# A change to a kernel

A Trainium2 kernel in Tile. Each change is traced through the code before it is run; then its result is given, and at the end why.

## The inputs

From the reference program:

~~~python
D_MODEL = 1024
BATCH = 1
SEQ = 1024
DEPTH = 2
CTX_LEN = 256
GRID_W = 64
D_MIX = D_MODEL
EPS = 1e-6
A_HEADS = 4
A_DK = 128
A_DV = 128
A_QK_WIDTH = A_HEADS * A_DK
A_WIDTH = A_HEADS * A_DV
A_CONV = 5
A_CHUNK = 64
B_HEADS = 4
B_NOPE = 64
B_ROPE = 32
B_V = 64
B_Q_LORA = 192
B_KV_LORA = 128
B_WIDTH = B_HEADS * B_V
B_QBLOCK = 128
ROPE_THETA = 10000.0
C_WIDTH = D_MIX - A_WIDTH - B_WIDTH
C_CONV = 3
IN_SIZES = (A_QK_WIDTH, A_QK_WIDTH, A_WIDTH, A_WIDTH, 2 * A_HEADS, 2 * A_HEADS,
            B_Q_LORA, B_KV_LORA + B_ROPE, B_WIDTH,
            C_WIDTH, C_WIDTH, C_WIDTH, C_WIDTH)
N_IN = sum(IN_SIZES)
kernel_name = "hybrid_parallel_heads_dit_block"
F32 = jnp.float32
_drawn_inputs = setup_inputs
def setup_inputs(seed: int = 0) -> dict:
    key = jax.random.key(seed)
    ks = jax.random.split(key, 20)
    nrm = lambda k, shape, s: jax.random.normal(k, shape, F32) * s
    x = nrm(ks[0], (BATCH, SEQ, D_MODEL), 1.0)
    c = nrm(ks[1], (BATCH, D_MODEL), 1.0)
    ctx = nrm(ks[2], (BATCH, CTX_LEN, D_MODEL), 1.0)
    c_ctx = nrm(ks[3], (D_MODEL,), 1.0)
    w_ada = nrm(ks[4], (DEPTH, D_MODEL, 3 * D_MODEL), 0.5 * D_MODEL ** -0.5)
    b_ada = nrm(ks[5], (DEPTH, 3 * D_MODEL), 0.02)
    norm_g = 1.0 + nrm(ks[6], (DEPTH, D_MODEL), 0.1)
    w_in = nrm(ks[7], (DEPTH, D_MODEL, N_IN), D_MODEL ** -0.5)
    gdn_conv = nrm(ks[8], (DEPTH, A_CONV, 2 * A_QK_WIDTH + A_WIDTH), A_CONV ** -0.5)
    gdn_a_log = jnp.log(jax.random.uniform(ks[9], (DEPTH, 2, A_HEADS), F32, 1.0, 16.0))
    dt = jnp.exp(jax.random.uniform(ks[10], (DEPTH, 2, A_HEADS), F32, math.log(1e-3), math.log(1e-1)))
    gdn_dt_bias = dt + jnp.log(-jnp.expm1(-dt))
    gdn_norm_g = 1.0 + nrm(ks[11], (DEPTH, A_DV), 0.1)
    mla_q_norm_g = 1.0 + nrm(ks[12], (DEPTH, B_Q_LORA), 0.1)
    mla_w_qb = nrm(ks[13], (DEPTH, B_Q_LORA, B_HEADS * (B_NOPE + B_ROPE)), B_Q_LORA ** -0.5)
    mla_kv_norm_g = 1.0 + nrm(ks[14], (DEPTH, B_KV_LORA), 0.1)
    mla_w_kvb = nrm(ks[15], (DEPTH, B_KV_LORA, B_HEADS * (B_NOPE + B_V)), B_KV_LORA ** -0.5)
    conv_w = nrm(ks[16], (DEPTH, C_CONV, C_WIDTH), C_CONV ** -0.5)
    w_out = nrm(ks[17], (DEPTH, D_MIX, D_MODEL), D_MIX ** -0.5)
    final_norm_g = 1.0 + nrm(ks[18], (D_MODEL,), 0.1)
    return {"x": x, "c": c, "ctx": ctx, "c_ctx": c_ctx, "w_ada": w_ada, "b_ada": b_ada,
            "norm_g": norm_g, "w_in": w_in, "gdn_conv": gdn_conv, "gdn_a_log": gdn_a_log,
            "gdn_dt_bias": gdn_dt_bias, "gdn_norm_g": gdn_norm_g, "mla_q_norm_g": mla_q_norm_g,
            "mla_w_qb": mla_w_qb, "mla_kv_norm_g": mla_kv_norm_g, "mla_w_kvb": mla_w_kvb,
            "conv_w": conv_w, "w_out": w_out, "final_norm_g": final_norm_g}
def setup_inputs(seed=0):
    import zlib
    import numpy as np
    out = dict(_drawn_inputs(seed))
    spreads = {}
    factors = {'ctx': 4.294,
     'c_ctx': 5.896,
     'gdn_norm_g': 2.864,
     'mla_q_norm_g': 8.0,
     'mla_w_qb': 4.418,
     'mla_kv_norm_g': 8.0}
    for name, (base, spread) in spreads.items():
        noise = np.random.default_rng([zlib.crc32(name.encode()), seed]).standard_normal(out[name].shape)
        drawn = base * np.exp(spread * noise) if base else spread * noise
        out[name] = __import__('jax').numpy.asarray(drawn.astype(out[name].dtype))
    for name, factor in factors.items():
        out[name] = (out[name] * factor).astype(out[name].dtype)
    return out
~~~

## The kernel

This version passes the check below. Parts that the changes do not touch are left out, as marked.

~~~python
from contextlib import ExitStack
import concourse.bass as bass
import concourse.tile as tile
from concourse import mybir
from concourse._compat import with_exitstack
F32 = mybir.dt.float32
F32R = mybir.dt.float32r
ACTF = mybir.ActivationFunctionType
ALU = mybir.AluOpType
AX = mybir.AxisListType
D = 1024
KD = 8
NT = 10
NX = 8
TOK = 1280
# ... lines 16 to 22 stand in the diff
@with_exitstack
def kernel_body(
    ctx: ExitStack,
    tc: tile.TileContext,
    x: bass.AP,
    ctx_in: bass.AP,
    cvec: bass.AP,
    w_ada: bass.AP,
    b_ada: bass.AP,
    vecs: bass.AP,
    w_blk: bass.AP,
    w_ab: bass.AP,
    gdn_a_log: bass.AP,
    gdn_dt_bias: bass.AP,
    mla_w_qb: bass.AP,
    mla_w_kvb: bass.AP,
# ... lines 39 to 44 stand in the diff
    DEPTH = w_ada.shape[0]
    sb = ctx.enter_context(tc.tile_pool(name="sb", bufs=1))
    ps = ctx.enter_context(tc.tile_pool(name="ps", bufs=1, space=bass.MemoryType.PSUM))
    dr = ctx.enter_context(tc.tile_pool(name="dr", bufs=1, space=bass.MemoryType.DRAM))
    BUFS = {"B16": 7, "B4": 2, "W8": 2, "T5": 5, "P4": 4, "P2": 7, "sm": 4, "h5": 2, "br": 1, "st": 8}
    def st(shape, tag, dtype=F32, name=None):
        return sb.tile(shape, dtype, tag=tag, name=name or tag, bufs=BUFS[tag])
    def const(shape, name, dtype=F32):
        return sb.tile(shape, dtype, tag=name, name=name, bufs=1)
    def bank():
        return ps.tile([128, 512], F32, tag="b", name="bank", bufs=8)
    def dram(shape, name):
        return dr.tile(shape, F32, tag=name, name=name, bufs=1)
    V, A, P, T, S = nc.vector, nc.scalar, nc.gpsimd, nc.tensor, nc.sync
    def bc(ap, n):
        return ap.unsqueeze(2).to_broadcast([ap.shape[0], ap.shape[1], n])
    def split(raw, hi, lo, eng=V):
        A.activation(out=hi, in_=raw, func=ACTF.Copy)
        eng.tensor_tensor(out=lo, in0=raw, in1=hi.bitcast(F32), op=ALU.subtract)
    def copy_a(out, in_):
        A.activation(out=out, in_=in_, func=ACTF.Copy)
    def mm3(outp, pairs):
        n = len(pairs)
        for q, (lh, rh) in enumerate(pairs):
            T.matmul(outp, lhsT=lh, rhs=rh, start=q == 0, stop=q == n - 1)
    class Sched:
# ... lines 71 to 73 left out
        def add(self, *gens):
            for g in gens:
                self.lanes.append([self.now, g])
# ... lines 77 to 82 left out
        def tick(self, dt):
            self.now += dt
            for lane in list(self.lanes):
                if lane[0] <= self.now:
                    d = next(lane[1], self)
                    if d is self:
                        self.lanes.remove(lane)
                    else:
                        lane[0] = self.now + (3.0 if d is None else d)
        def until(self, cond):
            n = 0
            while not cond():
                self.tick(1.0)
                n += 1
                assert n < 3000
    sch = Sched()
    class Flags(dict):
        def put(self, key, delay=0.0):
            self[key] = sch.now + delay
        def ok(self, *keys):
            return all(k in self and self[k] <= sch.now for k in keys)
    ccol = st([128, 2, KD], "sm", name="ccol")
    S.dma_start(out=ccol, in_=cvec)
    cst = const([128, C_END], "cst")
    ident = cst[:, C_ID:C_ID + 128]
    cos = cst[:, C_COS:C_COS + 128].rearrange("p (t f) -> p t f", t=8)
    sin = cst[:, C_SIN:C_SIN + 128].rearrange("p (t f) -> p t f", t=8)
    half = const([128, NT], "half")
    P.memset(half, 0.5)
    nhalf = const([128, 4], "nhalf")
    P.memset(nhalf, -0.5)
# ... lines 114 to 120 stand in the diff
    mm_d = dram([NT, 128, 4, 128], "mm_d")
    e_d = dram([NT, 128, 4, 128], "e_d")
    nn_d = dram([NT, 128, 2, 4, 128], "nn_d")
    qk_d = dram([NT, 128, 2, 4, 128], "qk_d")
    o_d = dram([NT, 128, 4, 128], "o_d")
    xs_d = dram([NT, 128, D], "xs_d")
    row_d = dram([3, 80, 128], "row_d")
    mb_d = dram([NT, 4, 128, 32], "mb_d")
    blk_o = dram([3, 2, 4, 4, 128, 32], "blk_o")
    csl = const([128, KD, 32], "csl")
    gt = {nm: const([128, NT, 8], nm) for nm in ("beta", "gc", "negeg", "bco", "bd", "gtot")}
# ... lines 132 to 139 left out
    P.memset(csl, 0.0)
    LY = [dict(A2=const([128, 2, KD], f"A2{l}"), B2=const([128, 2, KD], f"B2{l}"), col=const([128, 102], f"col{l}"),
               gate=dram([2, D], f"gate_d{l}")) for l in range(DEPTH)]
    def vectors(l):
        S.dma_start(out=LY[l]["col"], in_=vecs[l])
    csum = cst[:, C_SUM:C_SUM + 32]
    class Ada:
# ... lines 147 to 156 left out
        def bias(self, q):
# ... lines 158 to 161 left out
        def close(self, third, q, pm, brow=None):
# ... lines 163 to 171 left out
            p3 = pc[:, 0:4].rearrange("p (b t) -> p b t", b=2)
# ... lines 173 to 211 left out
        S.dma_start(out=xt, in_=x_src(l, i))
# ... lines 213 to 216 left out
        A.activation(out=jk, in_=xt, func=ACTF.Square, accum_out=s2)
# ... lines 218 to 222 left out
    def h_tile(l, i, xn, h):
# ... lines 224 to 226 left out
        for q in range(2):
            pt = bank()
# ... lines 229 to 231 left out
            for k in range(4):
                kk = 4 * q + k
                A.activation(out=hm[:, k], in_=pt[:, k * 128:(k + 1) * 128], func=ACTF.Identity,
                             scale=y["A2"][:, t, kk:kk + 1], bias=y["B2"][:, t, kk:kk + 1])
            hi, lo = (w[:, 4 * q:4 * q + 4, off:off + 128] for w in h)
# ... lines 237 to 239 left out
    A.activation(out=csl[:, :, 0:2].rearrange("p k t -> p t k"), in_=ccol, func=ACTF.Silu)
# ... lines 241 to 246 left out
    S.dma_start(out=cst[:, 0:C_UP], in_=cst_in[:, 0:C_UP])
# ... lines 248 to 254 left out
    def load_w(l, c0):
        wr = st([128, KD, 128], "P4", name="wr")
        S.dma_start(out=wr, in_=w_blk[l, (c0 - (O_ZB - O_AB if c0 >= O_ZB else 0)) // 128])
# ... lines 258 to 262 left out
    for l in range(DEPTH):
        last = l == DEPTH - 1
        n_act = NX if last else NT
        col = LY[l]["col"]
        wm, wmf = [], Flags()
        def load_mla(ahead=2):
            wm.extend(st([128, KD, N_AB], "B16", F32R, name=f"wm_{w}") for w in ("hi", "lo"))
            def get(k2):
                wr = st([128, 2, N_AB], "P4", name="wr")
# ... lines 272 to 274 left out
            for k2 in range(4):
                yield 2.0
                kk = slice(2 * k2, 2 * k2 + 2)
# ... lines 278 to 281 left out
        def rope(dst, i, nh):
            x0, x1 = dst[..., 0::2], dst[..., 1::2]
            t = st([128, 4, 4, 16], "sm", name="rt")
            cb = cos[:, i:i + 1, :].to_broadcast([128, nh, 16])
            sb_ = sin[:, i:i + 1, :].to_broadcast([128, nh, 16])
            P.tensor_tensor(t[:, 0, 0:nh], x0, cb, ALU.mult)
            P.tensor_tensor(t[:, 1, 0:nh], x1, sb_, ALU.mult)
            P.tensor_tensor(t[:, 2, 0:nh], x0, sb_, ALU.mult)
            P.tensor_tensor(t[:, 3, 0:nh], x1, cb, ALU.mult)
            P.tensor_tensor(x0, t[:, 0, 0:nh], t[:, 1, 0:nh], ALU.subtract)
            P.tensor_tensor(x1, t[:, 2, 0:nh], t[:, 3, 0:nh], ALU.add)
# ... lines 293 to 312 left out
        def to_rows(src, slot):
            pr = bank()
# ... lines 315 to 364 left out
        class Block:
# ... lines 366 to 370 left out
            def split(self):
                self.w = split_w(self.wr)
            def mm(self, g):
                t0, n = GROUPS[g]
                pb = bank()
# ... lines 376 to 383 left out
        def conv(pad, taps, hi):
            acc = st([128, PADW], "T5", name="acc")
# ... lines 386 to 397 left out
        def conv_block(nm, h):
            n_tok = 1024 if (last and nm == "q") else TOK
            hi = 1026 if n_tok == 1024 else 1286
            base = {"q": 0, "k": 4, "v": 8}[nm] + h
            hold = {}
            def post0(b):
# ... lines 404 to 411 left out
                acc = conv(pad, [t * 12 + base for t in range(5)], hi)
# ... lines 413 to 418 left out
            def src(i):
# ... lines 420 to 423 left out
            def post1(b):
# ... lines 425 to 429 left out
                for g, t0, n, _ in parts(n_tok):
                    pt = bank()
                    i0, m = t0 // 128, n // 128
                    for i in range(m):
                        T.transpose(pt[:, i * 128:(i + 1) * 128], src(i0 + i), ident)
                    p3 = pt[:, 0:n].rearrange("p (i d) -> p i d", i=m)
# ... lines 436 to 448 left out
                if nm == "k" and h == 3:
                    r2 = st([128, 4, NT], "h5", name="r2")
# ... lines 451 to 470 left out
        def z_block(base, j, dst):
            hold = {}
            def post_g(b, g):
                t0, n = GROUPS[g]
# ... lines 475 to 486 left out
        def c_block(j, part):
            hi = 1026 if last else 1286
            def post0(b):
                pr = parts(n_tok_a)
# ... lines 491 to 504 left out
                else:
                    acc = keep["a"]
# ... lines 507 to 538 left out
        def prep_q(i):
# ... lines 540 to 548 left out
            pq = bank()
# ... lines 550 to 555 left out
        def base_inverse(bt, tiles):
            while not prepped.ok("rows", *tiles):
                yield 1.0
            i0 = min(tiles[0], NT - 4) if len(tiles) == 4 else 2
# ... lines 560 to 575 left out
            for k in range(31, 0, -1):
                w = 32 - k
                pr = st([128, 256], "sm", name="pr")
# ... lines 579 to 587 left out
        def merge(i, bt, tl):
# ... lines 589 to 634 left out
            for q, (d, a, e) in enumerate(prs):
                fn = copy_a if q % 2 else (lambda o, n: V.tensor_copy(out=o, in_=n))
# ... lines 637 to 647 left out
            for h in range(4):
                for d in range(2):
                    a, e = 64 * d, 64 * (1 - d)
                    T.matmul(n23[a:a + 64, h, :], lhsT=Z2[e:e + 64, h, :], rhs=N[e:e + 64, d, h, e:e + 64],
                             start=True, stop=True, tile_position=(e, a))
            for d in range(2):
                a, e = 64 * d, 64 * (1 - d)
                copy_a(N[a:a + 64, d, :, e:e + 64], n23[a:a + 64])
# ... lines 656 to 659 left out
        def run_blocks(blocks, hooks):
            n = len(blocks)
            for q in range(n):
# ... lines 663 to 665 left out
                for n_g, (g, _, w, _) in enumerate(parts(b.n_tok)):
# ... lines 667 to 669 left out
                if q + 2 < n:
                    blocks[q + 2].split()
                if q + 3 < n:
                    blocks[q + 3].load()
                if q == n - 2:
                    load_qkv()
                b.post0(b)
# ... lines 677 to 698 stand in the diff
                yield 1.0
# ... lines 700 to 705 stand in the diff
            yield 3.0
            pt = bank()
            T.transpose(pt[:, 0:128], mk[:, 0:128], ident)
            T.transpose(pt[0:32, 128:256], mk[:, 128:160], ident)
            cs = slice(i * 128, (i + 1) * 128)
            copy_a(ckv[0][:, cs], pt[:, 0:128])
            copy_a(pes[64:96, cs], pt[0:32, 128:256])
# ... lines 713 to 747 stand in the diff
        bl += [conv_block("v", h) for h in range(4)]
        bl += [z_block(O_ZA, j, za_d) for j in range(2, 4)] + [z_block(O_ZB, j, zb_d) for j in range(2)]
        todo = [8, 9] * last + [i for i in range(NT) if i < NX or not last]
        def mla_next():
            i = todo.pop(0)
            mla_tile(i)
            sch.tick(3.7)
        def fill(cond):
            while not cond():
                if todo and wmf.ok(0) and hdone.ok(todo[0]):
                    mla_next()
                else:
                    sch.tick(1.0)
                    assert sch.now < 1e4, (l, todo, hdone, wmf)
        free = Flags()
        def adas():
            yield from Ada(l, (2,)).lane()
            if not last:
# ... lines 766 to 822 left out
        S.dma_start(out=dtb[:, 0], in_=gdn_dt_bias[l].rearrange("a b -> (a b)").partition_broadcast(128))
        S.dma_start(out=dtb[:, 1], in_=gdn_a_log[l].rearrange("a b -> (a b)").partition_broadcast(128))
# ... lines 825 to 851 left out
        def start_prep():
            sch.pool([prep(i) for bt in batches for i in bt], 1)
        def start_base():
# ... lines 855 to 857 left out
            sch.add(bases())
        def start_merge():
            todo_m = list(merges)
            def worker(first):
                while todo_m:
                    if first or (len(based) == 3 and free.ok("ada", "q")):
                        yield from todo_m.pop(0)
                    else:
                        yield 1.0
            sch.add(worker(True), worker(False))
        def start_kv():
            sch.pool([kv_lane(i) for i in range(NT)], 3)
        sch.add(gates_())
        if last:
            sch.add(adas())
        run_blocks(bl, {4: start_prep, 5: start_base, 9: start_prep_q, 8: start_merge, 21: start_kv})
        sch.until(lambda: len(kvf) == NT)
        wk, ckv, pes = qkv["wk"], qkv["c"], qkv["pe"]
# ... lines 876 to 882 stand in the diff
            wv = wk[:, :, 256:512]
            mm3(pv[:, 0:256], ((ckv[0][:, cs], wv[:, 0]), (ckv[1][:, cs], wv[:, 0]), (ckv[0][:, cs], wv[:, 1])))
            copy_a(vx[:, i], pv[:, 0:256])
        def k_pair(h0):
            ws = wk[:, :, 64 * h0:64 * h0 + 128]
            for g in (2, 0, 1):
                t0, n = GROUPS[g]
                cs = slice(t0, t0 + n)
                pk = bank()
                mm3(pk[:, 0:n], ((ws[:, 0], ckv[0][:, cs]), (ws[:, 0], ckv[1][:, cs]), (ws[:, 1], ckv[0][:, cs])))
                for r in range(2):
                    h = h0 + r
                    hi, lo = (kh[:, h, cs], kl[:, h, cs]) if g < 2 else (kc[:, 0, h, :], kc[:, 1, h, :])
# ... lines 896 to 970 stand in the diff
        def rslot():
            rpos["n"] = (rpos["n"] + 1) % 14
            return ring[rpos["n"] // 8][:, rpos["n"] % 8]
        seen = {}
        recurred = Flags()
        def recur(d):
            Sd = ring[1][:, 6 + d]
            def load(i):
                ld = {}
                for nm, src in (("vr", vr_d[i]), ("n", nn_d[i, :, d]), ("kt", kt_d[i])):
                    ld[nm] = rslot()
                    S.dma_start(out=ld[nm], in_=src)
                if i < n_act:
                    ld["qk"] = rslot()
                    S.dma_start(out=ld["qk"], in_=qk_d[i, :, d])
                    if i != order[d][0]:
                        ld["qd"] = rslot()
                        S.dma_start(out=ld["qd"], in_=row_d[1, i * 8 + g0:i * 8 + g0 + 4, :].partition_broadcast(128))
                return ld
            g0 = 4 * d
            nxt = None
            for s, i in enumerate(order[d]):
                if nxt is None:
                    while not merged.ok(i):
                        yield 1.0
                    nxt = load(i)
                    yield 3.0
                ld = nxt
                nxt = None
                need_o = i < n_act
                qd = ld.get("qd")
                X = ld["vr"]
                if s:
                    p3 = bank().rearrange("p (h f) -> p h f", h=4)
# ... lines 1005 to 1024 left out
                for h in range(4):
                    T.matmul(d3[:, h], lhsT=ld["kt"][:, h], rhs=vd[:, h], start=True, stop=True)
                if need_o:
                    o3 = bank().rearrange("p (h f) -> p h f", h=4)
                    for h in range(4):
                        if s:
                            T.matmul(o3[:, h], lhsT=qd[:, h], rhs=Sd[:, h], start=True, stop=False)
                        T.matmul(o3[:, h], lhsT=ld["qk"][:, h], rhs=vv[:, h], start=not s, stop=True)
                if s:
                    for h in range(4):
                        V.scalar_tensor_tensor(out=Sd[:, h], in0=Sd[:, h], scalar=gtot[:, i, g0 + h:g0 + h + 1], in1=d3[:, h],
                                               op0=ALU.mult, op1=ALU.add)
                else:
                    V.tensor_copy(out=Sd, in_=d3)
                if need_o:
                    ot = st([128, 4, 128], "P2", name="ot")
                    if i in seen:
                        S.dma_start(out=ot, in_=o_d[i])
                        V.tensor_tensor(out=ot, in0=o3, in1=ot, op=ALU.add)
                    else:
                        copy_a(ot, o3)
                    S.dma_start(out=o_d[i], in_=ot)
                    seen[i] = True
                if s + 1 < NT and merged.ok(order[d][s + 1]):
                    nxt = load(order[d][s + 1])
# ... lines 1050 to 1063 stand in the diff
        wof = Flags()
        def load_wo():
            while not recurred.ok(0, 1):
                yield 1.0
            for nm, src in (("gate_x", LY[l]["gate"][0]), ("gate_c", final_norm_g if last else LY[l]["gate"][1])):
                gates.append(st([128, D], "B4", name=nm))
                S.dma_start(out=gates[-1], in_=src.partition_broadcast(128))
            for q in range(2):
                wh = st([128, KD, 512], "B16", F32R, name="wo_hi")
                wl = st([128, KD, 512], "B16", F32R, name="wo_lo")
                yield from load_wo_half(q, wh, wl)
# ... lines 1075 to 1094 stand in the diff
            so = st([128, 4], "st", name="so")
            jk = st([128, 128], "h5", name="jk4")
            for h in range(4):
                A.activation(out=jk, in_=ot[:, h], func=ACTF.Square, accum_out=so[:, h:h + 1])
            V.scalar_tensor_tensor(out=so, in0=so, scalar=1.0 / 128, in1=s_2[:, :, i], op0=ALU.mult, op1=ALU.mult)
            P.tensor_scalar(so, so, 1.0, EPS, ALU.mult, ALU.add)
            P.tensor_tensor(so, so, nhalf[:, 0:4], ALU.pow)
# ... lines 1102 to 1104 left out
            pt = bank()
            for h in range(4):
                T.transpose(pt[:, h * 128:(h + 1) * 128], ot[:, h], ident)
            V.scalar_tensor_tensor(out=raw[:, 0:4, :], in0=pt.rearrange("p (h f) -> p h f", h=4), scalar=col[:, 74:75], in1=za,
                                   op0=ALU.mult, op1=ALU.mult)
            mix = st([128, 2, KD, 128], "W8", F32R, name="mix")
            split(raw[:, 0:4], mix[:, 0, 0:4], mix[:, 1, 0:4])
            split(raw[:, 4:8], mix[:, 0, 4:8], mix[:, 1, 4:8], P)
# ... lines 1113 to 1115 left out
            for q in range(2):
                pw = bank()
                wh, wl = wo[q]
                mm3(pw, [(mix[:, a_, k], w_[:, k]) for a_, w_ in ((0, wh), (1, wh), (0, wl)) for k in range(KD)])
                cs = slice(512 * q, 512 * q + 512)
# ... lines 1121 to 1123 left out
                if last:
                    if q == 0:
                        sf = st([128, 2], "st", name="sf")
                    A.activation(out=tm, in_=xt[:, cs], func=ACTF.Square, scale=D ** -0.5, accum_out=sf[:, q:q + 1])
            if not last:
                S.dma_start(out=xs_d[i], in_=xt)
                return
            V.scalar_tensor_tensor(out=sf[:, 0:1], in0=sf[:, 0:1], scalar=EPS, in1=sf[:, 1:2], op0=ALU.add, op1=ALU.add)
            P.tensor_tensor(sf[:, 0:1], sf[:, 0:1], nhalf[:, 0:1], ALU.pow)
            for q in range(2):
                cs = slice(512 * q, 512 * q + 512)
                V.scalar_tensor_tensor(out=xt[:, cs], in0=xt[:, cs], scalar=sf[:, 0:1], in1=gates[1][:, cs], op0=ALU.mult, op1=ALU.mult)
                S.dma_start(out=out[0, i * 128:(i + 1) * 128, cs], in_=xt[:, cs])
        done, hdone, zpre = {}, Flags(), []
        fg = [finish(i) for i in act]
        hg.clear()
        def ahead(q):
            for lag in (2, 1, 0):
                if 0 <= q - lag < n_act:
                    next(fg[q - lag], None)
        def h_lane(i, nl):
            xn = x_norm(done[i], done[i] if i in act[6:9] else None)
            yield 2.0
            while grp(i) == 1 and not wof.ok(1):
                yield 1.0
            if grp(i) not in hg:
                hg[grp(i)] = alloc_h(grp(i))
# ... lines 1151 to 1178 stand in the diff
            if q < n_act + 2:
                sch.tick(10.4)
            if last:
                continue
            if q > n_act:
                zpre.append(split_w(zr))
            if n_act <= q < n_act + 2:
                zr = load_w(l + 1, O_ZA + 128 * (q - n_act))
            if q == n_act + 2:
                wof.put(1)
            sch.add(h_lane(act[q - 3], l + 1))
_OUTS = [((1, 1024, 1024), 'float32')]
def _constants():
    import numpy as np
    a = np.zeros((128, C_END), np.float32)
    a[:, C_ID:C_ID + 128] = np.eye(128)
    a[:, C_UP:C_UP + 128] = np.triu(np.ones((128, 128)))
    a[:, C_LO:C_LO + 128] = np.tril(np.ones((128, 128)))
    a[:, C_ONE:C_ONE + 128] = 1.0
    r = np.repeat(np.arange(16), 64).astype(np.float32)
    w = np.tile(np.arange(64), 16).astype(np.float32)
    inv = np.power(np.float32(10000.0), -np.arange(8, dtype=np.float32) / np.float32(8)).astype(np.float32)
    ang = np.concatenate([r[:, None] * inv, w[:, None] * inv], axis=-1).astype(np.float32)
# ... lines 1202 to 1213 stand in the diff
    depth = inputs["w_in"].shape[0]
    rows = np.zeros((depth, 102, 128), np.float32)
    rows[:, 0:60] = inputs["gdn_conv"].reshape(depth, 60, 128)
    rows[:, 60:68] = inputs["norm_g"].reshape(depth, 8, 128)
# ... lines 1218 to 1224 stand in the diff
    blocks = np.concatenate([w[..., 0:O_AB], w[..., O_ZB:]], axis=-1)
    given = {
        "x": inputs["x"],
        "ctx": inputs["ctx"],
        "cvec": np.stack([inputs["c"][0], inputs["c_ctx"]]).reshape(2, KD, 128).transpose(2, 0, 1),
        "w_ada": inputs["w_ada"],
        "b_ada": inputs["b_ada"],
        "vecs": rows.transpose(0, 2, 1),
        "w_blk": blocks.reshape(depth, 128, KD, -1, 128).transpose(0, 3, 1, 2, 4),
        "w_ab": w[..., O_AB:O_ZB],
# ... lines 1235 to 1241 stand in the diff
    import concourse.bacc as _bacc
    import concourse.tile as _tile
    from concourse import mybir as _mybir
    from concourse.bass_utils import run_bass_kernel_spmd as _run
    nc = _bacc.Bacc("TRN2", target_bir_lowering=False, num_devices=1)
    arrays, args = {}, []
    for name, a in _layout(inputs).items():
        arrays[f"in_{name}_dram"] = a
        args.append(nc.dram_tensor(f"in_{name}_dram", a.shape, _mybir.dt.from_np(a.dtype), kind="ExternalInput").ap())
    for i, (shape, dtype) in enumerate(_OUTS):
        dt = _mybir.dt.from_np(_np.dtype(dtype))
        args.append(nc.dram_tensor(f"out_{i}_dram", shape, dt, kind="ExternalOutput").ap())
# ... lines 1254 to 1258 left out
~~~

## The check

Each version is built for the chip and then run in the instruction-level simulator with its race detector on. The run must end, and the outputs must be finite and agree with the reference within bounds. A version can fail by a data race, a semaphore race, a deadlock, NaN or inf, wrong values, a read of memory that it has not written, or a refusal by the build. The simulator fills memory that was never written with NaN and refuses most reads of bytes that still belong to an earlier tile. Tile gives a tile its slot at its first write; tiles of one tag take their slots in the order in which the code first writes them, while other ready work may be reordered; a deadlock over slots is found when the kernel is built. The race detector takes semaphore waits and drains, with what follows from them, as order. Queue order serves between TensorE's matmuls and transposes, except in the row-tile case below; on another engine it does not order a compute instruction's write after an earlier compute instruction's read, whatever the distance. It also counts as data races, when nothing orders them, two engines on one PSUM bank and 32-partition quadrant, reads included; two matmuls from different row tiles of one tiling mode into one bank and quadrant; and two Pool instructions in which different Q7 cores both read or both write the same 16 partitions, the cores being counted from each operand's start partition. A wait on an engine's compute instruction covers its earlier compute instructions. Most reads of SBUF or PSUM bytes last written under another tensor's name are refused, padding included.

## Change 1, to the kernel above

~~~diff
--- before.py
+++ after.py
@@ -16,7 +16,7 @@
 EPS = 1e-6
 O_Q, O_K, O_V, O_ZA, O_AB, O_ZB, O_H, O_BG, O_CG, O_ZC = 0, 512, 1024, 1536, 2048, 2416, 2672, 2928, 3184, 3440
 N_AB = 368
-C_ID, C_SUM, C_UP, C_LO, C_ONE, C_COS, C_SIN, C_SEL, C_END = 0, 128, 160, 288, 416, 544, 672, 800, 1056
+C_ID, C_SUM, C_UP, C_LO, C_ONE, C_COS, C_SIN, C_END = 0, 128, 160, 288, 416, 544, 672, 800
 GROUPS = ((0, 512), (512, 512), (1024, 256))
 SEGS = ((0, 2, 1024), (1024, 1030, 256))
 PADW = 1288
@@ -39,6 +39,7 @@
     w_out: bass.AP,
     final_norm_g: bass.AP,
     cst_in: bass.AP,
+    rot_in: bass.AP,
     out: bass.AP,
 ):
     nc = tc.nc
@@ -114,7 +115,7 @@
     za_d = dram([4, 128, TOK], "za_d")
     zb_d = dram([2, 128, TOK], "zb_d")
     cx_d = dram([2, 128, TOK], "cx_d")
-    bx_d = dram([128, NT, 2, 128], "bx_d")
+    bx_d = dram([2, 128, TOK], "bx_d")
     mla_d = dram([NT, 128, 352], "mla_d")
     kt_d = dram([NT, 128, 4, 128], "kt_d")
     vr_d = dram([NT, 128, 4, 128], "vr_d")
@@ -677,22 +678,29 @@
         qkv = {}
         sc = 96.0 ** -0.5
         def load_qkv():
-            wq_r = st([128, 2, 384], "P4", name="wq_r")
-            S.dma_start(out=wq_r[:, 0], in_=mla_w_qb[l, 0:128, :])
-            S.dma_start(out=wq_r[0:64, 1], in_=mla_w_qb[l, 128:192, :])
+            wq_r = st([128, 2, 4, 128], "P4", name="wq_r")
+            hq = mla_w_qb[l].rearrange("p (h f) -> p h f", h=4)
+            S.dma_start(out=wq_r[:, 0, :, 0:96], in_=hq[0:128])
+            for r in range(2):
+                S.dma_start(out=wq_r[64 * r:64 * r + 64, 1, :, 0:96], in_=hq[128:192])
             wk_r = st([128, 512], "P2", name="wk_r")
             for w in range(2):
                 S.dma_start(out=wk_r[:, 256 * w:256 * w + 256].rearrange("p (h f) -> p h f", h=4),
                             in_=mla_w_kvb[l].rearrange("p (h s f) -> s p h f", h=4, s=2)[w])
-            wq = st([128, 2, 2, 384], "W8", F32R, name="wq")
-            for b_, m in ((0, 128), (1, 64)):
-                V.tensor_scalar(wq_r[0:m, b_], wq_r[0:m, b_], col[0:m, 75 + b_:76 + b_], sc, ALU.mult, ALU.mult)
-                split(wq_r[0:m, b_], wq[0:m, 0, b_], wq[0:m, 1, b_])
+            wq = st([128, 4, 4, 128], "W8", F32R, name="wq")
+            for b_ in range(2):
+                V.tensor_scalar(wq_r[:, b_, :, 0:96], wq_r[:, b_, :, 0:96], col[:, 75 + b_:76 + b_], sc, ALU.mult, ALU.mult)
+                P.tensor_scalar(wq_r[:, b_, :, 96:128:2], wq_r[:, b_, :, 65:96:2], -1.0, None, ALU.mult)
+                P.tensor_copy(out=wq_r[:, b_, :, 97:128:2], in_=wq_r[:, b_, :, 64:96:2])
+            split(wq_r[:, 0], wq[:, 0], wq[:, 1])
+            copy_a(wq[:, 2], wq_r[:, 1])
+            V.tensor_tensor(out=wq[0:64, 3], in0=wq_r[0:64, 1], in1=wq[0:64, 2].bitcast(F32), op=ALU.subtract)
+            P.memset(wq[64:128, 3].bitcast(F32), 0.0)
             wk = st([128, 2, 512], "P4", F32R, name="wk")
             V.tensor_scalar(wk_r, wk_r, col[:, 77:78], None, ALU.mult)
             split(wk_r, wk[:, 0], wk[:, 1])
             qkv.update(wq=wq, wk=wk)
-            sch.add(q_tile(act[0]))
+            sch.add(q_rows(qgs[0]))
         kvf = Flags()
         def kv_lane(i):
             while len(merged) < NT:
@@ -700,6 +708,7 @@
             if "c" not in qkv:
                 qkv["c"] = [st([128, TOK], "T5", F32R, name=f"ckv{w}") for w in range(2)]
                 qkv["pe"] = st([128, TOK], "T5", name="pes")
+                P.memset(qkv["pe"][96:97], 1.0)
             ckv, pes = qkv["c"], qkv["pe"]
             mk = st([128, 160], "P2", name="mk")
             S.dma_start(out=mk, in_=mla_d[i, :, 192:352])
@@ -713,35 +722,52 @@
             V.tensor_tensor(out=ckv[1][:, cs], in0=pt[:, 0:128], in1=ckv[0][:, cs].bitcast(F32), op=ALU.subtract)
             kvf.put(i)
         act = [i for i in (8, 9, 0, 1, 2, 3, 4, 5, 6, 7) if i < n_act]
-        Q = {}
-        def q_tile(i):
-            mq = st([128, 192], "P2", name="mq")
-            S.dma_start(out=mq, in_=mla_d[i, :, 0:192])
+        qgs = [g for g in (2, 0, 1) if g < 2 or not last]
+        QA, Q = {}, {}
+        def q_rows(g):
+            t0, n = GROUPS[g]
+            i0, m = t0 // 128, n // 128
+            mqs = []
+            for j in range(0, m, 2):
+                mqs.append(st([128, 2, 192], "P2", name="mq"))
+                S.dma_start(out=mqs[-1], in_=mla_d[i0 + j:i0 + j + 2, :, 0:192].rearrange("i p f -> p i f"))
+            rot = None
+            if g < 2:
+                rot = st([128, 512], "P2", name="rot")
+                S.dma_start(out=rot[64:128], in_=rot_in[:, t0:t0 + n])
             yield 3.0
-            pt = bank()
-            T.transpose(pt[:, 0:128], mq[:, 0:128], ident)
-            T.transpose(pt[0:64, 128:256], mq[:, 128:192], ident)
-            qa = st([128, 2, 2, 128], "P2", F32R, name="qa")
-            for b_, m in ((0, 128), (1, 64)):
-                src = pt[0:m, b_ * 128:b_ * 128 + 128]
-                copy_a(qa[0:m, 0, b_], src)
-                V.tensor_tensor(out=qa[0:m, 1, b_], in0=src, in1=qa[0:m, 0, b_].bitcast(F32), op=ALU.subtract)
-            yield 2.0
-            pq = bank()
-            mm3(pq[:, 0:384], [(qa[0:m, a_, b_], qkv["wq"][0:m, w_, b_]) for b_, m in ((0, 128), (1, 64)) for a_, w_ in ((0, 0), (1, 0), (0, 1))])
-            qs = st([128, 4, 96], "P2", name="qs")
-            copy_a(qs.rearrange("p h f -> p (h f)"), pq[:, 0:384])
-            if i < NX:
-                rope(qs[:, :, 64:96], i, 4)
-            yield 6.0
-            pt = bank()
-            for h in range(4):
-                T.transpose(pt[0:96, h * 128:(h + 1) * 128], qs[:, h, :], ident)
-            qt = st([128, 2, 4, 128], "P4", F32R, name="qt")
-            p3 = pt[0:96].rearrange("p (h f) -> p h f", h=4)
-            copy_a(qt[0:96, 0], p3)
-            V.tensor_tensor(out=qt[0:96, 1], in0=p3, in1=qt[0:96, 0].bitcast(F32), op=ALU.subtract)
-            Q[i] = dict(qt=qt, sums=st([128, 4, 3], "st", name="sums"), P={}, PT={}, o={})
+            pt0, pt1 = bank(), bank()
+            for j in range(m):
+                T.transpose(pt0[:, j * 128:(j + 1) * 128], mqs[j // 2][:, j % 2, 0:128], ident)
+                T.transpose(pt1[0:64, j * 128:(j + 1) * 128], mqs[j // 2][:, j % 2, 128:192], ident)
+            qa = st([128, 2, 512], "T5", F32R, name="qa")
+            qb = st([128, 512], "P2", F32R, name="qb")
+            copy_a(qa[:, 0, 0:n], pt0[:, 0:n])
+            copy_a(qb[0:64, 0:n], pt1[0:64, 0:n])
+            V.tensor_tensor(out=qa[:, 1, 0:n], in0=pt0[:, 0:n], in1=qa[:, 0, 0:n].bitcast(F32), op=ALU.subtract)
+            V.tensor_tensor(out=qb[64:128, 0:n], in0=pt1[0:64, 0:n], in1=qb[0:64, 0:n].bitcast(F32), op=ALU.subtract)
+            QA[g] = (qa, qb, rot)
+        def q_head(g, h):
+            n = GROUPS[g][1]
+            qa, qb, rot = QA[g]
+            wq = qkv["wq"]
+            pq = bank()[:, 0:n]
+            mm3(pq, [(wq[:, 0, h], qa[:, 0, 0:n]), (wq[:, 0, h], qa[:, 1, 0:n]), (wq[:, 1, h], qa[:, 0, 0:n]),
+                     (wq[:, 2, h], qb[:, 0:n]), (wq[:, 3, h], qb[:, 0:n])])
+            qt = st([128, 2, 512], "P4", F32R, name="qt")
+            hi, lo = qt[:, 0, 0:n], qt[:, 1, 0:n]
+            w = 96 if rot is None else 64
+            copy_a(hi[0:w], pq[0:w])
+            V.tensor_tensor(out=lo[0:w], in0=pq[0:w], in1=hi[0:w].bitcast(F32), op=ALU.subtract)
+            if rot is not None:
+                r1 = st([128, 512], "P2", name="r1")
+                r2 = st([128, 512], "P2", name="r2")
+                V.tensor_tensor(out=r1[64:96], in0=pq[64:96], in1=rot[64:96], op=ALU.mult)
+                V.tensor_tensor(out=r2[64:96], in0=pq[96:128], in1=rot[96:128], op=ALU.mult)
+                P.tensor_tensor(r1[64:96], r1[64:96], r2[64:96], ALU.add)
+                copy_a(hi[64:96], r1[64:96])
+                P.tensor_tensor(lo[64:96], r1[64:96], hi[64:96].bitcast(F32), ALU.subtract)
+            Q[g, h] = dict(qt=qt, nm=st([128, 4], "st", name="nm"))
         z2 = [z_block(O_ZA, j, za_d) for j in range(2)]
         bl = [conv_block(nm, h) for nm in ("k", "q") for h in range(4)]
         bl += [c_block(j, q) for j in range(2) for q in range(4)]
@@ -876,7 +902,8 @@
         kh = st([128, 4, 1024], "B16", F32R, name="kh")
         kl = st([128, 4, 1024], "B16", F32R, name="kl")
         kc = st([128, 2, 4, 256], "W8", F32R, name="kc")
-        vx = st([128, NT, 256], "B16", name="vx")
+        vt = st([128, 8, 512], "B16", name="vt")
+        vx = vt[:, 0:5].rearrange("p a (b f) -> p (a b) f", b=2)
         def v_tile(i):
             cs = slice(i * 128, (i + 1) * 128)
             pv = bank()
@@ -896,75 +923,84 @@
                     pr = pk[64 * r:64 * r + 64, 0:n]
                     copy_a(hi[0:64], pr)
                     V.tensor_tensor(out=lo[0:64], in0=pr, in1=hi[0:64].bitcast(F32), op=ALU.subtract)
-                    copy_a(hi[64:96], pes[64:96, cs])
+                    copy_a(hi[64:97], pes[64:97, cs])
                     (V if h < 2 else P).tensor_tensor(out=lo[64:96], in0=pes[64:96, cs], in1=hi[64:96].bitcast(F32), op=ALU.subtract)
-        def a_parts(i):
-            return [(g, t0, n) for g, (t0, n) in enumerate(GROUPS) if i < NX or g == 2]
-        def a_scores(i, h):
-            q = Q[i]
-            qt = q["qt"]
-            pr = a_parts(i)
+        def a_keys(g):
+            return [8, 9] if g == 2 else list(range(NT))
+        def key_tile(h, kt):
+            if kt < NX:
+                return kh[:, h, kt * 128:(kt + 1) * 128], kl[:, h, kt * 128:(kt + 1) * 128]
+            return kc[:, 0, h, (kt - NX) * 128:(kt - NX + 1) * 128], kc[:, 1, h, (kt - NX) * 128:(kt - NX + 1) * 128]
+        def a_max(g, h, j):
+            q = Q[g, h]
             mx = st([128, 4], "st", name="mx")
-            banks = []
-            for g, t0, n in pr:
+            for gk, (t0, n) in enumerate(GROUPS):
+                if g == 2 and gk < 2:
+                    continue
                 pb = bank()
-                kk = (kh[0:96, h, t0:t0 + n], kl[0:96, h, t0:t0 + n]) if g < 2 else (kc[0:96, 0, h, :], kc[0:96, 1, h, :])
-                mm3(pb[:, 0:n], ((qt[0:96, 0, h], kk[0]), (qt[0:96, 1, h], kk[0]), (qt[0:96, 0, h], kk[1])))
-                V.tensor_reduce(mx[:, g:g + 1], pb[:, 0:n], AX.X, ALU.max)
-                banks.append(pb)
-            g0 = pr[0][0]
-            nm = st([128, 1], "st", name="nm")
-            V.tensor_reduce(nm, mx[:, g0:3], AX.X, ALU.max, negate=True)
-            p = st([128, TOK], "T5", name="prob")
-            for (g, t0, n), pb in zip(pr, banks):
-                A.activation(out=p[:, t0:t0 + n], in_=pb[:, 0:n], func=ACTF.Exp, bias=nm, scale=1.0, accum_out=q["sums"][:, h, g:g + 1])
-            q["P"][h] = p
-        def a_trans(i, h):
-            q = Q[i]
-            p = q["P"].pop(h)
-            pb = st([128, TOK], "T5", name="probT")
-            for g, t0, n in a_parts(i):
-                pT = bank()
-                for k in range(n // 128):
-                    T.transpose(pT[:, k * 128:(k + 1) * 128], p[:, t0 + k * 128:t0 + (k + 1) * 128], ident)
-                if g == 1:
-                    V.tensor_copy(out=pb[:, t0:t0 + n], in_=pT[:, 0:n])
-                else:
-                    copy_a(pb[:, t0:t0 + n], pT[:, 0:n])
-            q["PT"][h] = pb
-        def a_pv(i, pair):
-            q = Q[i]
-            kts = list(range(NT)) if i < NX else [8, 9]
-            if pair == 0:
-                q["po"] = bank()
-            o3 = q["po"].rearrange("p (w f) -> p w f", w=4)
-            for kt in kts:
+                T.matmul(pb[:, 0:n], lhsT=q["qt"][0:96, 0, j * 128:(j + 1) * 128],
+                         rhs=kh[0:96, h, t0:t0 + n] if gk < 2 else kc[0:96, 0, h, :], start=True, stop=True)
+                V.tensor_reduce(mx[:, gk:gk + 1], pb[:, 0:n], AX.X, ALU.max)
+            V.tensor_reduce(q["nm"][:, j:j + 1], mx[:, 2 if g == 2 else 0:3], AX.X, ALU.max, negate=True)
+        def a_shift(g, h):
+            q = Q[g, h]
+            n = GROUPS[g][1]
+            pn = bank()
+            for j in range(n // 128):
+                T.transpose(pn[0:1, j * 128:(j + 1) * 128], q["nm"][:, j:j + 1], ident)
+            copy_a(q["qt"][96:97, 0, 0:n], pn[0:1, 0:n])
+        def a_scores(u, kts):
+            g, pair = u["g"], u["pair"]
+            n = GROUPS[g][1]
+            pts = [st([128, 2, 512], "T5", name="probT") for _ in range(2)]
+            for kk, kt in enumerate(kts):
+                for r in range(2):
+                    h = 2 * pair + r
+                    qt = Q[g, h]["qt"]
+                    hi, lo = key_tile(h, kt)
+                    pb = bank()[:, 0:n]
+                    mm3(pb, [(hi[0:97], qt[0:97, 0, 0:n]), (hi[0:96], qt[0:96, 1, 0:n]), (lo[0:96], qt[0:96, 0, 0:n])])
+                    A.activation(out=pts[r][:, kk, 0:n], in_=pb, func=ACTF.Exp)
+                sch.tick(0.0028 * n)
+            return pts
+        def a_pv(u, kts, pts):
+            g, pair = u["g"], u["pair"]
+            n = GROUPS[g][1]
+            keys = a_keys(g)
+            if "po" not in u:
+                u["po"] = bank()
+            for kk, kt in enumerate(kts):
                 for r in range(2):
                     hh = 2 * pair + r
-                    T.matmul(o3[64 * r:64 * r + 64, pair, :], lhsT=vx[:, kt, hh * 64:hh * 64 + 64],
-                             rhs=q["PT"][hh][:, kt * 128:(kt + 1) * 128], start=kt == kts[0], stop=kt == kts[-1],
-                             tile_position=(0, 64 * r))
-            if pair == 1:
-                sm = st([128, 4], "st", name="smr")
-                g0 = a_parts(i)[0][0]
-                V.tensor_reduce(sm, q["sums"][:, :, g0:3], AX.X, ALU.add)
-                V.reciprocal(out=sm, in_=sm)
-                q["sm"] = sm
-        def a_out(i):
-            q = Q.pop(i)
-            o3 = q["po"].rearrange("p (w f) -> p w f", w=4)
-            p4 = bank()
-            T.transpose(p4[0:4, 0:128], q["sm"], ident)
-            r4 = st([4, 128], "h5", name="r4")
-            copy_a(r4, p4[0:4, 0:128])
-            zb = st([128, 2, 128], "sm", name="zb")
-            S.dma_start(out=zb, in_=zb_d[:, :, i * 128:(i + 1) * 128].rearrange("b p t -> p b t"))
-            yield 3.0
-            for w in range(2):
-                T.matmul(o3[:, 2 + w, :], lhsT=cst[0:4, C_SEL + 128 * w:C_SEL + 128 * w + 128], rhs=r4, start=True, stop=True)
-            V.tensor_tensor(out=zb, in0=o3[:, 2:4, :], in1=zb, op=ALU.mult)
-            V.tensor_tensor(out=zb, in0=o3[:, 0:2, :], in1=zb, op=ALU.mult)
-            S.dma_start(out=bx_d[:, i], in_=zb)
+                    T.matmul(u["po"][64 * r:64 * r + 64, 0:n], lhsT=vx[:, kt, hh * 64:hh * 64 + 64], rhs=pts[r][:, kk, 0:n],
+                             start=kt == keys[0], stop=kt == keys[-1], tile_position=(0, 64 * r))
+            for r in range(2):
+                acc = vt[:, 5 + r, 0:n]
+                ab_ = [pts[r][:, kk, 0:n] for kk in range(2)]
+                if kts[0] == keys[0]:
+                    ins = [(ab_[0], ab_[1])]
+                else:
+                    ins = [(acc, ab_[0]), (acc, ab_[1])]
+                for a0, a1 in ins:
+                    if r:
+                        P.tensor_tensor(acc, a0, a1, ALU.add)
+                    else:
+                        V.tensor_tensor(out=acc, in0=a0, in1=a1, op=ALU.add)
+        def a_out(u):
+            g, pair = u["g"], u["pair"]
+            t0, n = GROUPS[g]
+            zb = st([128, 512], "P2", name="zb")[:, 0:n]
+            S.dma_start(out=zb, in_=zb_d[pair, :, t0:t0 + n])
+            yield 1.5
+            sm = bank()[:, 0:n]
+            for r in range(2):
+                T.matmul(sm[64 * r:64 * r + 64], lhsT=cst[:, C_ONE:C_ONE + 64], rhs=vt[:, 5 + r, 0:n], start=True, stop=True,
+                         tile_position=(0, 64 * r))
+            rc = vt[:, 7, 0:n]
+            V.reciprocal(out=rc, in_=sm)
+            V.tensor_tensor(out=rc, in0=u["po"][:, 0:n], in1=rc, op=ALU.mult)
+            P.tensor_tensor(zb, zb, rc, ALU.mult)
+            S.dma_start(out=bx_d[pair, :, t0:t0 + n], in_=zb)
         order = ([8, 9] + list(range(8)), [9, 8] + list(range(7, -1, -1)))
         ring = [st([128, 8, 4, 128], "B16", name=f"ring{q}") for q in range(2)]
         rpos = {"n": 0}
@@ -1050,14 +1086,40 @@
                 yield 2.0
             recurred.put(d)
         sch.add(recur(0), recur(1))
+        units = [dict(g=g, pair=p) for g in qgs for p in range(2)]
+        def heads(u):
+            return [(u["g"], 2 * u["pair"] + r) for r in range(2)]
+        def maxes(u):
+            for j in range(GROUPS[u["g"]][1] // 128):
+                for g, h in heads(u):
+                    yield a_max(g, h, j)
+        def warm(u, vs):
+            for g, h in heads(u):
+                q_head(g, h)
+            sch.tick(2.4)
+            mg = maxes(u)
+            for i in vs:
+                next(mg, None)
+                v_tile(i)
+                sch.tick(0.9)
+            for _ in mg:
+                sch.tick(0.6)
         k_pair(0)
         sch.tick(1.7)
-        for i in range(NT):
-            v_tile(i)
-            sch.tick(0.4)
+        sch.until(lambda: qgs[0] in QA)
+        warm(units[0], range(8 if last else NT))
         k_pair(2)
-        sch.until(lambda: act[0] in Q)
-        units = [(i, h) for i in act for h in range(4)]
+        sch.tick(1.7)
+        if last:
+            for i in (8, 9):
+                v_tile(i)
+            sch.tick(0.8)
+        else:
+            warm(units[1], ())
+            sch.add(q_rows(0))
+        for u in units[:1 if last else 2]:
+            for gh in heads(u):
+                a_shift(*gh)
         nu = len(units)
         wo = []
         gates = []
@@ -1075,20 +1137,18 @@
                 wo.append((wh, wl))
             wof.put(0, 3.0)
         def load_wo_half(q, wh, wl):
-            for k2 in range(4):
-                kk = slice(2 * k2, 2 * k2 + 2)
-                wr = st([128, 2, 512], "P4", name="wr")
-                S.dma_start(out=wr, in_=w_out[l, 256 * k2:256 * k2 + 256, 512 * q:512 * q + 512].rearrange("(k p) f -> p k f", p=128))
-                yield 3.0
-                for j in range(2):
-                    split(wr[:, j], wh[:, 2 * k2 + j], wl[:, 2 * k2 + j], P)
-                    yield 1.5
+            for k in range(KD):
+                wr = st([128, 512], "P2", name="wr")
+                S.dma_start(out=wr, in_=w_out[l, 128 * k:128 * k + 128, 512 * q:512 * q + 512])
+                yield 1.5
+                split(wr, wh[:, k], wl[:, k], P)
+                yield 1.5
         def finish(i):
             raw = st([128, KD, 128], "P4", name="raw")
             ot = st([128, 4, 128], "P2", name="ot2")
             za = st([128, 4, 128], "P2", name="za")
             S.dma_start(out=ot, in_=o_d[i])
-            S.dma_start(out=raw[:, 4:6, :], in_=bx_d[:, i])
+            S.dma_start(out=raw[:, 4:6, :], in_=bx_d[:, :, i * 128:(i + 1) * 128].rearrange("b p t -> p b t"))
             S.dma_start(out=raw[:, 6:8, :], in_=cx_d[:, :, i * 128:(i + 1) * 128].rearrange("b p t -> p b t"))
             S.dma_start(out=za, in_=za_d[:, :, i * 128:(i + 1) * 128].rearrange("b p t -> p b t"))
             yield 3.0
@@ -1151,28 +1211,48 @@
             yield from h_tile(nl, i, xn, hg[grp(i)])
             hdone.put(i, 1.0)
         sch.add(load_wo())
-        for u in range(nu + 3):
-            if u < nu:
-                i, h = units[u]
-                n = act.index(i) + 1
-                a_scores(i, h)
-                if h == 0 and n < n_act:
-                    sch.add(q_tile(act[n]))
-                if h == 3 and n < n_act:
-                    sch.until(lambda: act[n] in Q)
-            sch.tick(1.7)
-            if 2 <= u and u - 2 < nu and units[u - 2][1] % 2 == 1:
-                i, h = units[u - 2]
-                a_pv(i, h // 2)
-                if h == 3:
-                    sch.add(a_out(i))
-            if 1 <= u <= nu:
-                a_trans(*units[u - 1])
-            if u in (nu - 5, nu - 2, nu + 1):
-                sch.until(lambda: len(recurred) == 2)
-                ahead((u - nu + 5) // 3)
-            sch.tick(1.8)
-        sch.until(lambda: wof.ok(0) and not Q)
+        prev = None
+        for x_, u in enumerate(units):
+            g = u["g"]
+            keys = a_keys(g)
+            steps = [keys[q:q + 2] for q in range(0, len(keys), 2)]
+            warmed = 1 if last else 2
+            nxt = units[x_ + 1] if warmed <= x_ + 1 < nu else None
+            mg = maxes(nxt) if nxt else None
+            for q, kts in enumerate(steps):
+                pts = a_scores(u, kts)
+                if prev:
+                    a_pv(*prev)
+                    if prev[0] is not u:
+                        sch.add(a_out(prev[0]))
+                        for gh in heads(prev[0]):
+                            Q.pop(gh)
+                    sch.tick(0.0035 * GROUPS[prev[0]["g"]][1])
+                prev = (u, kts, pts)
+                if nxt:
+                    if q == 0:
+                        sch.until(lambda: nxt["g"] in QA)
+                        for gh in heads(nxt):
+                            q_head(*gh)
+                        sch.tick(2.4)
+                        if nxt["pair"] == 1 and nxt["g"] == 0:
+                            sch.add(q_rows(1))
+                    many = 8 if len(steps) == 1 else (0, 2, 3, 3, 0)[q]
+                    for _ in range(many):
+                        next(mg)
+                        sch.tick(0.6)
+                    if q == len(steps) - 1:
+                        for gh in heads(nxt):
+                            a_shift(*gh)
+                if x_ == nu - 1 and q in (1, 3):
+                    sch.until(lambda: len(recurred) == 2)
+                    ahead(q // 2)
+        a_pv(*prev)
+        sch.add(a_out(prev[0]))
+        Q.clear()
+        ahead(2)
+        sch.tick(1.8)
+        sch.until(lambda: wof.ok(0))
         for q in range(3, n_act + 3):
             ahead(q)
             next(fg[q - 3], None)
@@ -1202,12 +1282,10 @@
     for off, fn in ((C_COS, np.cos), (C_SIN, np.sin)):
         t = fn(ang).astype(np.float32).reshape(8, 128, 16)
         a[:, off:off + 128] = t.transpose(1, 0, 2).reshape(128, 128)
-    for q in range(2):
-        for m in range(128):
-            a[2 * q + m // 64, C_SEL + 128 * q + m] = 1.0
+    rot = np.concatenate([np.repeat(fn(ang), 2, axis=1).T for fn in (np.cos, np.sin)]).astype(np.float32)
     for t in range(2):
         a[t::32, C_SUM + t] = 1.0
-    return a
+    return a, rot
 def _layout(inputs):
     import numpy as np
     inputs = {name: np.asarray(a) for name, a in inputs.items()}
@@ -1218,7 +1296,7 @@
     rows[:, 68:74] = inputs["conv_w"].reshape(depth, 6, 128)
     rows[:, 74] = inputs["gdn_norm_g"]
     rows[:, 75] = inputs["mla_q_norm_g"][:, 0:128]
-    rows[:, 76, 0:64] = inputs["mla_q_norm_g"][:, 128:192]
+    rows[:, 76] = np.tile(inputs["mla_q_norm_g"][:, 128:192], (1, 2))
     rows[:, 77] = inputs["mla_kv_norm_g"]
     rows[:, 78:102] = inputs["b_ada"].reshape(depth, 24, 128)
     w = inputs["w_in"].reshape(depth, KD, 128, -1).transpose(0, 2, 1, 3)
@@ -1235,7 +1313,7 @@
     }
     for name in ("gdn_a_log", "gdn_dt_bias", "mla_w_qb", "mla_w_kvb", "w_out", "final_norm_g"):
         given[name] = inputs[name]
-    given["cst"] = _constants()
+    given["cst"], given["rot"] = _constants()
     return {name: np.ascontiguousarray(a) for name, a in given.items()}
 def kernel(**inputs):
     import numpy as _np
~~~

### Trace

1. Hunks in order.
- Constants: `C_SEL` goes, `C_END` is 800; `rot_in` is added; `bx_d` becomes `[2, 128, TOK]`.
- `load_qkv`: `wq_r` `[128,2,4,128]` (P4, 4 KiB), `wq` `[128,4,4,128]` (W8, 8 KiB), rotated weight columns 96..127.
- `kv_lane`: ones in row 96 of `pes`.
- `q_rows`/`q_head` replace `q_tile`: tags P2, T5, P4, st.
- `vt` (B16, 16 KiB) holds `vx` in rows 0..4, accumulators in 5 and 6, scratch in 7.
- `k_pair` copies rows 64..96; attention produces keys-by-queries scores.
- `load_wo_half` moves from P4 to P2; `finish` reads the new `bx_d`; the main loop runs over units.
- Host: `rot` is returned, and row 76 is tiled twice.

2. Weights. Is every element of `wq_r` written? Plane 0 columns 0..95 are loaded on 128 rows; plane 1 is loaded on rows 0..63 and 64..127 by the `r` loop. Columns 96:128:2 receive −(65:96:2) and 97:128:2 receive 64:96:2, 16 each, after the scaling. Gains match, since row 76 is tiled to 128. `wq[:, 2]` has hi on both halves; `wq[0:64, 3]` is lo and `wq[64:128, 3]` is zeroed. With `qb` holding hi in 0..63 and lo in 64..127, the last two products give hi·hi + hi·lo + lo·hi. All of `wq` is written.

3. Can the build object to `P.memset(wq[64:128, 3].bitcast(F32), 0.0)`, which feeds an F32R matmul? Start 64, 64 partitions, and Pool writes SBUF only. Zero needs no rounding. The Trainium skill does not say how a builder treats the view; a residual doubt only.

4. Rotary form. Host rows: `np.repeat(fn(ang), 2, axis=1).T` is `[32,1024]`, cos then sin, 64 rows; `rot[64:128]` has cos at 64..95 and sin at 96..127. The even output is x0·cos − x1·sin, the odd is x1·cos + x0·sin, as in `rope`. `r2[64:96]` takes `pq[96:128]` and `rot[96:128]`: one PSUM and one SBUF input, so VectorE has only one PSUM tensor, and no two SBUF tensors in different quadrants.

5. Pool cores. `P.tensor_tensor(r1[64:96], r1[64:96], r2[64:96])` runs on cores 0 and 1, as does the following `lo[64:96]` write, with equal start partitions. Could another Pool operation starting at 0 meet those bytes? The other new P2 tiles are first written by DMA, ACT or DVE, under tile dependencies on the old tile's release, which puts a wait between. `P.memset(qkv["pe"][96:97])` touches only partition 96, whereas Pool's `pes` reads cover 64..95.

6. Shift row. `copy_a(hi[64:97], pes[64:97, cs])` copies 33 rows: 64..95 from the transposes, 96 from the memset over all of TOK. `a_shift` writes `qt[96:97, 0, 0:n]` from `pn[0:1]`, all n columns, with `nm` columns 0..n/128−1 written by `a_max`. `hi[0:97]` against `qt[0:97, 0]` therefore adds −max; the lo products use 0:96. The max uses only hi·hi and is rounded to F32R: does exp overflow? The same shift multiplies numerator and denominator, so it cancels; the discrepancy is a rounding part of the scores, far from exp's limits.

7. Who emits `a_shift` before `a_scores`? Layer 0: units (2,0),(2,1),(0,0),(0,1),(1,0),(1,1); the first two are shifted before the loop. Unit 1 has one step, `many = 8`, and unit (0,0) has 4·2 = 8 maxes. Later units have five steps with 0+2+3+3+0 = 8. The last layer has four units, the first shifted before the loop. All counts match, so `next(mg)` never runs out.

8. `q_rows` order. Layer 0: group 2 from `load_qkv`, group 0 after `warm(units[1], ())`, group 1 when `nxt` is (0,1). Last layer: group 0, then group 1 during unit 0. Each `until` has its producer. Whether `mla_d` tiles 0..3 precede the first read rests on lines left out.

9. `vt[:, 5+r]`: is it overwritten before `a_out` reads it? The lane is added at t in the next unit's step 0, after that unit's first `a_scores`. For n = 512 the tick is 1.79; the lane next runs from t+3.29. With a `nxt`, tick 2.4 reaches t+4.19. In the last unit, step 1's two 1.43 ticks reach t+4.66, before `a_pv` at that step writes acc. For n = 256: 0.90, due t+2.40, and 2.4 brings t+3.30. Closed on all units. The first add takes both probabilities, so no stale acc is read.

10. PSUM. `po` accumulates over keys with start at `keys[0]` and stop at `keys[-1]`; `tile_position=(0, 64 * r)` writes quadrants 0–1 and 2–3. A `first_mm` clears only the bank × quadrants it writes, as the Trainium skill's PSUM page states, so r = 1 leaves r = 0 intact. Row tile is 0 for both, hence no row-tile collision. Live banks are two `po` at most plus short ones and the recurrences; eight suffice on the printed lines.

11. Slots, by code order. T5 (5): ckv ×2, pes, qa = 4 just before attention, and all ckv/pes reads are emitted before `probT`; then qa + 2 previous + 2 new = 5. P4 (4): two units' `qt`; `wk` is last read by `k_pair(2)` and `v_tile`, before the fourth `qt`. W8 (2): `wq` ends at unit nu−2, and `mix` comes after. B16 (7): kh, kl, vt, two rings and the two `KQ` tiles that the recurrences read = 7; `load_wo` starts only after both recurrences, so 3 + 4 = 7.

12. P2 (7): rot, qb, r1, r2, zb, wr = 6 at a `q_head` after the recurrences, which hold `vd` in P2 while they run. In the tail, two `finish` pairs (4), wr and zb make 6. In the last layer's end of the blocks, mq ×2, rot and three mk make 6 beside the z blocks' hidden use: the thinnest place, not decidable from left-out lines.

13. `bx_d`: is a tile loaded before its writer is emitted? Layer 0's `ahead(0..2)` reads tiles 8, 9, 0; the last layer's, 0, 1, 2; `ahead(3)` reads 1 or 3. Their groups' `a_out` calls ran earlier. Group 1 tiles come after a further 10.4 tick, past the last `a_out`'s 1.5. In that final lane, `po` and acc have no later overwriting unit.

14. Arithmetic of the output: `vx[:, kt, 64 columns]` transposed against `probT` gives value dims by queries; ones against acc gives the row sums on the same 64 partitions; zb_d[pair] has the same rows. `raw[:, 4:6]` reads `b p t`, consistent. Argument order ends cst, rot, out, matching the signature.

15. Weighing. No certain fault was found. The riskiest new access is acc reuse between units, closed by `sch.tick(2.4)` or the two `a_scores` ticks before the next `a_pv`. Remaining doubt lies in P2/T5 pressure beside hidden lines (deadlock) and the bitcast memset (build). The forecast is a pass.

Verdict before the run: it passes the check (chance of passing: 75 in 100).

### Result

The version passed the check.

## Why change 1 passed

A near version deadlocked:

~~~text
DeadlockException: Deadlock detected!
Tile brow_10124 (needed by I-10125, InstDMACopy from kernel.py::161) is waiting for a slot of tag 'br' of pool 'sb' (bufs=1); all of that tag's slots are held by brow_9952.
Tile qt_5896 (needed by I-5897, InstActivation from kernel.py::66) is waiting for a slot of tag 'P4' of pool 'sb' (bufs=4); all of that tag's slots are held by qt_5705, qt_5715, qt_5886, wk_5472.
If the tiles on a line above must be live at the same time, raise bufs= for their tag or give some of them another tag.
  line 1332, in kernel: with _tile.TileContext(nc, schedule_with_timeline_sim=True) as tc:
~~~

From that version to this one:

~~~diff
--- before.py
+++ after.py
@@ -1108,5 +1108,5 @@
         sch.tick(1.7)
         sch.until(lambda: qgs[0] in QA)
-        warm(units[0], range(8 if last else 5))
+        warm(units[0], range(8 if last else NT))
         k_pair(2)
         sch.tick(1.7)
@@ -1116,5 +1116,5 @@
             sch.tick(0.8)
         else:
-            warm(units[1], range(5, NT))
+            warm(units[1], ())
             sch.add(q_rows(0))
         for u in units[:1 if last else 2]:
~~~

The easiest break was tag `P4`, `"P4": 4`. In layer 0, `warm(units[0], ...)` makes two `qt` that live until `a_shift` and `a_scores`, emitted after both warms. `warm(units[1], ...)` makes two more. With `wk` that is five tiles, so the fourth `qt` takes the slot of `wk`. All reads of `wk` must therefore precede it. They do here: `k_pair(0)`, then `warm(units[0], range(8 if last else NT))` with every layer-0 `v_tile`, then `k_pair(2)`, then `warm(units[1], ())`, which reads no `wk`.

The near version left `v_tile(5)` to `v_tile(9)` in `warm(units[1], range(5, NT))`, after both `q_head` calls. Its message fits: `qt_5896` waits while `qt_5705, qt_5715, qt_5886, wk_5472` hold `P4`, likely unit 0's pair, unit 1's first head and `wk`. The circle likely closes through the banks. After `v_tile(5)`, the second `a_max` reads `qt_5896`; its bank is first written before those of `v_tile(6)` to `v_tile(9)`, which must finish before `wk` is released. The `brow` line is likely a consequence.

The deciding rule, slots at first write and in code order within a tag, comes from the check's statement; the holders come from the message.

On a chip. No chip run of this version is shown, and a pass in the simulator leaves that open.

The trace in hindsight. The deciding step was 11: `wk` "is last read by `k_pair(2)` and `v_tile`, before the fourth `qt`". That is true of the printed code and is the very order the near version broke, although step 15 named `acc` reuse as the riskiest access.

Step 12's list "rot, qb, r1, r2, zb, wr = 6 at a `q_head`" does not mention `ot` of `recur`, also `P2`. The printed lines have no `yield` between the first write of `ot` and its last read, the store to `o_d[i]`, so no `q_head` is emitted between them, and `ot` adds nothing to that count in code order.

Step 10's bank count, and step 12's end of the blocks, rested on left-out lines. The pass settles the doubts of steps 3, 8 and 12 for build and simulator.

To carry over. When a change lets tiles of a new, longer-lived kind share a tag with an operand tile, count the tag in code order, and check that every read of the tile whose slot is reused is emitted before the first write of the tile that takes it.
